# A change to a kernel

A Trainium2 kernel in raw Bass. Each change is traced through the code before it is run; then its result is given, and at the end why.

## The inputs

From the reference program:

~~~python
D_MODEL = 1024
BATCH = 1
SEQ = 256
DEPTH = 1
N_MIXERS = 2
ATT_HEADS = 8
ATT_HEAD_DIM = D_MODEL // ATT_HEADS
MOBA_BLOCK = 256
MOBA_TOPK = 3
MOBA_QUERY_CHUNK = 32
MLSTM_HEADS = 8
MLSTM_DV = D_MODEL // MLSTM_HEADS
MLSTM_DQK = MLSTM_DV // 2
MLSTM_CHUNK = 64
GATE_SOFTCAP = 15.0
D_FF = 4 * D_MODEL
RMS_EPS = 1e-6
N_ATTN_LAYERS = (DEPTH + N_MIXERS - 1) // N_MIXERS
N_MLSTM_LAYERS = DEPTH // N_MIXERS
DEPTH_2 = 2
N_A_LAYERS = DEPTH_2 // 2
N_B_LAYERS = DEPTH_2 - N_A_LAYERS
HGRN_EXPAND = 128
HGRN_HEADS = D_MODEL // HGRN_EXPAND
HGRN_DK = HGRN_EXPAND
HGRN_DV = D_MODEL // HGRN_HEADS
HGRN_D_KEY = HGRN_HEADS * HGRN_DK
HGRN_D_VAL = HGRN_HEADS * HGRN_DV
HGRN_CHUNK = 64
NSA_HEADS = 16
NSA_KV_HEADS = 4
NSA_GROUP = NSA_HEADS // NSA_KV_HEADS
NSA_HEAD_DIM = D_MODEL // NSA_HEADS
NSA_Q_WIDTH = NSA_HEADS * NSA_HEAD_DIM
N_BRANCH = 3
CMP_BLOCK = 32
CMP_STRIDE = 16
CMP_HIDDEN = 256
SEL_BLOCK = 64
N_SELECT = 16
WINDOW = 512
Q_BLOCK = 128
ROPE_THETA = 10000.0
def setup_inputs(seed=0):
    out = dict(first_inputs(seed))
    for name, value in second_inputs(seed + 1).items():
        if name != "x":
            out[name + "_2"] = value
    return out
def setup_inputs(seed=0):
    import zlib
    import numpy as np
    out = dict(_drawn_inputs(seed))
    spreads = {}
    factors = {'ada_b_2': 3.36,
     'norm_mix_2': 8.0,
     'norm_ffn_2': 8.0,
     'hgrn_out_norm_2': 8.0,
     'kv_ada_b_2': 8.0,
     'kv_norm_2': 28.311,
     'nsa_k_norm_2': 28.271,
     'cmp_pos_2': 34.426,
     'nsa_q_norm_2': 28.24}
    for name, (base, spread) in spreads.items():
        noise = np.random.default_rng([zlib.crc32(name.encode()), seed]).standard_normal(out[name].shape)
        drawn = base * np.exp(spread * noise) if base else spread * noise
        out[name] = __import__('jax').numpy.asarray(drawn.astype(out[name].dtype))
    for name, factor in factors.items():
        out[name] = (out[name] * factor).astype(out[name].dtype)
    return out
~~~

## The kernel

This version passes the check below. Parts that the changes do not touch are left out, as marked.

~~~python
from contextlib import ExitStack
import numpy as np
import concourse.bass as bass
from concourse import mybir
F32 = mybir.dt.float32
F32R = mybir.dt.float32r
BF16 = mybir.dt.bfloat16
ALU = mybir.AluOpType
ACT = mybir.ActivationFunctionType
AX = mybir.AxisListType.X
P = 128
T = 256
TT = T // P
D = 1024
KD = D // P
# ... lines 16 to 29 left out
Q_QKV = 0
Q_WO = Q_QKV + N_QKV
Q_FF1 = Q_WO + N_ACC
Q_HIN = Q_FF1 + N_FF1
Q_HOUT = Q_HIN + N_HIN
Q_F2A = Q_HOUT + N_ACC
# ... lines 36 to 105 left out
def build(nc, a, out):
    with ExitStack() as ctx:
        def sb(name, shape, dt=F32):
            return ctx.enter_context(nc.sbuf_tensor(name, shape, dt))
        def sem(name):
            return ctx.enter_context(nc.semaphore(name))
        raw = sb("raw", [P, 4, 2048])
        whi = sb("whi", [P, 4, 2048], F32R)
        wlo = sb("wlo", [P, 4, 2048], F32R)
# ... lines 115 to 133 left out
        zrow = sb("zrow", [1, 512], BF16)
        identb = sb("identb", [P, P], BF16)
        causb = sb("causb", [P, 384], BF16)
        AR = 16592
        arena = sb("arena", [P, AR])
        psum = ctx.enter_context(nc.psum_tensor("psum", [P, 8, 512], F32))
# ... lines 140 to 151 left out
        xf = area(AR - 2048, KD, T)
# ... lines 153 to 231 left out
        raw_full = [sem(f"raw_full{s}") for s in range(4)]
        hi_ready = [sem(f"hi_ready{s}") for s in range(4)]
        lo_ready = [sem(f"lo_ready{s}") for s in range(4)]
        used = [sem(f"used{s}") for s in range(4)]
        ada_full = [sem(f"ada_full{s}") for s in range(2)]
# ... lines 237 to 243 stand in the diff
        aff_ready = sem("aff_ready")
        p_sq, p_rstd, p_res = [sem("p_" + s) for s in ("sq", "rstd", "res")]
        evac_a, evac_d = sem("evac_a"), sem("evac_d")
        acc_done, acc_half = sem("acc_done"), sem("acc_half")
        half_hi, half_lo = sem("half_hi"), sem("half_lo")
        act_done, gate_done, h_turned, h_sq, h_hi, h_lo = [sem(s) for s in ("act_done", "gate_done", "h_turned", "h_sq", "h_hi", "h_lo")]
        bg_turned, bg_saved = sem("bg_turned"), sem("bg_saved")
        a_qk, a_qks, a_s, a_m, a_e, a_pt, a_pts, a_o, a_os = [sem("a_" + s) for s in ("qk", "qks", "s", "m", "e", "pt", "pts", "o", "os")]
        t_turned, t_hi, t_x = sem("t_turned"), sem("t_hi"), sem("t_x")
        lev_in, dist_in, bias_ready = sem("lev_in"), sem("dist_in"), sem("bias_ready")
        g_d, g_f = sem("g_d"), sem("g_f")
        r_qk, r_qks, r_e, r_ee, r_z, r_k, r_s, r_am, r_o, r_os = [
            sem("r_" + s) for s in ("qk", "qks", "e", "ee", "z", "k", "s", "am", "o", "os")]
        r_k7, r_c, r_cs = sem("r_k7"), sem("r_c"), sem("r_cs")
        g_hi, g_lo, ml_ready = sem("g_hi"), sem("g_lo"), sem("ml_ready")
        r_ms, r_rs, r_n = sem("r_ms"), sem("r_rs"), sem("r_n")
        nsa_in, norms_in = sem("nsa_in"), sem("norms_in")
        dve, actc, poolc = sem("dve_chain"), sem("act_chain"), sem("pool_chain")
        k_ = {n: sem("k_" + n) for n in ("even", "evens", "wgh", "wgl", "flat", "hid", "hidst", "hidT", "hids", "kc", "kcs", "sq", "rs", "kcd", "kct", "kcts",
                                         "vb", "vbs", "krope", "kT", "kTs", "g", "gts", "gT", "gs", "gm", "qsq", "ksq", "qT", "qTs", "qr0", "qr1", "qrT", "qrTs",
                                         "cs", "cm", "ce", "cp", "cT", "cTs", "co", "cos", "tables", "clear", "free", "mask")}
        w_s, w_m, w_e, w_pt, w_pts, w_o, w_os, w_sum, v_one = [sem("w_" + s) for s in ("s", "m", "e", "pt", "pts", "o", "os", "sum", "one")]
        out_done = sem("out_done")
# ... lines 267 to 274 left out
        def turn_half(en, chain, dst, x, tab, n, tmp):
# ... lines 276 to 281 left out
            chain(en.tensor_tensor(d1, d1, tmp, ALU.subtract))
# ... lines 283 to 293 left out
        def _(sp):
            def free_slot(s, n):
                if isinstance(n, int) and n == Q_CMP + 1:
                    sp.wait_ge(used[s], n)
                elif not isinstance(n, int) or n > 0:
                    wait(sp, hi_ready[s], n)
                    wait(sp, lo_ready[s], n)
            def wide(w, s, n, nb, width=512):
                free_slot(s, n)
                v = w.rearrange("(h kt p) n -> h p kt n", h=2, p=P)[s % 2]
                dst = raw[:, s, 0:4 * width].rearrange("p (k n) -> p k n", k=4)
                sp.dma_start(dst, v[:, :, bass.ds(nb * width, width)]).then_inc(raw_full[s], 32)
            def deep(w, s, n, g, kt=2):
                free_slot(s, n)
                v = w.rearrange("(r p) n -> p r n", p=P)
                dst = raw[:, s, 0:kt * D].rearrange("p (k n) -> p k n", k=kt)
                sp.dma_start(dst, v[:, bass.ds(g * kt, kt), :]).then_inc(raw_full[s], 32)
            def gated(w, s, n, fb):
                free_slot(s, n)
                v = w.rearrange("(h kt p) n -> h p kt n", h=2, p=P)[s % 2]
                dst = raw[:, s, :].rearrange("p (k n) -> p k n", k=4)
                sp.dma_start(dst[:, :, 0:256], v[:, :, bass.ds(fb * 256, 256)]).then_inc(raw_full[s], 16)
                sp.dma_start(dst[:, :, 256:512], v[:, :, bass.ds(fb * 256 + FFN, 256)]).then_inc(raw_full[s], 16)
            def pair(w, s, n, c0, c1):
                free_slot(s, n)
                v = w.rearrange("(h kt p) n -> h p kt n", h=2, p=P)[s % 2]
                dst = raw[:, s, :].rearrange("p (k n) -> p k n", k=4)
                sp.dma_start(dst[:, :, 0:256], v[:, :, bass.ds(c0, 256)]).then_inc(raw_full[s], 16)
                sp.dma_start(dst[:, :, 256:512], v[:, :, bass.ds(c1, 256)]).then_inc(raw_full[s], 16)
            def ada(w, half, m, nb):
                if not isinstance(m, int) or m > 0:
                    sp.wait_ge(ada_used[half], m)
                dst = adaw[:, half, :].rearrange("p (c k) -> p c k", c=2)
                sp.dma_start(dst, w.rearrange("(c p) k -> p c k", p=P)[:, bass.ds(nb * 4 + 2 * half, 2), :]).then_inc(ada_full[half], 16)
            def ada_block(m, half):
# ... lines 329 to 342 stand in the diff
            sp.dma_start(crow[:], a["c_2"][0].partition_broadcast(P)).then_inc(c_in, 16)
            wide(w, 3, 0, 1)
            sp.dma_start(small[:], a["k_small"]).then_inc(consts_in, 16)
            sp.dma_start(dist, a["k_dist"]).then_inc(dist_in, 16)
            for t in range(1, N_QKV + 1):
                for s in range(4):
                    if t < N_QKV:
                        wide(w, s, t + Q_QKV, 2 * t + s // 2)
# ... lines 351 to 362 left out
            for s in (0, 1):
                wide(up, s, Q_FF1, 0)
            def mlp1(t, m=None, more=None):
                if m is None:
                    deep(dn, 2, t + Q_FF1, 2 * t)
                    deep(dn, 3, t + Q_FF1, 2 * t + 1)
                wide(up, 0, t + Q_FF1 + 1, t + 1)
                if m is not None:
                    ada(a["ada_w_2"][m], 0, t + more, t + more - 6 * m)
                    ada(a["ada_w_2"][m], 1, t + more, t + more - 6 * m)
                wide(up, 1, t + Q_FF1 + 1, t + 1)
                if m is not None:
                    deep(dn, 2, t + Q_FF1, 2 * t)
                    deep(dn, 3, t + Q_FF1, 2 * t + 1)
# ... lines 377 to 382 left out
            with sp.Fori(4, N_FF1 - 1) as t:
# ... lines 384 to 417 left out
            sp.wait_ge(r_c, HH)
            for half in range(2):
                ada_block(A_HOUT, half)
            mlp2(0, Q_F2A, 0, (a["ada_w_2"][2], A_F2A, A_F2A - M_L2), first=True)
            with sp.Fori(M_KV - A_F2A, M_L3 - A_F2A) as t:
                mlp2(0, Q_F2A, t, (a["kv_ada_w_2"], t + A_F2A, t - (M_KV - A_F2A)))
            with sp.Fori(M_L3 - A_F2A, N_FF2 - 1) as t:
                mlp2(0, Q_F2A, t, (a["ada_w_2"][3], t + A_F2A, t - (M_L3 - A_F2A)))
            w = a["nsa_w_q_2"][0]
            wide(w, 0, Q_NQ, 0)
            for half in range(2):
                ada_block(M_END - 1, half)
            wide(w, 1, Q_NQ, 0)
            mlp2(0, Q_F2A, 10, last=True)
            for s in (2, 3):
                wide(w, s, Q_NQ, 1)
            w = a["nsa_w_kv_2"]
            for s in (0, 1):
                wide(w, s, Q_KVA, 0)
# ... lines 437 to 440 left out
            for s, n in ((2, Q_KVB), (3, Q_KVB), (0, Q_CMP), (1, Q_CMP)):
                free_slot(s, n)
                j, half = (0, s - 2) if s > 1 else (1, s)
                sp.dma_start(raw[:, s, :].rearrange("p (k n) -> p k n", k=8),
                             a["cmp_w1_2"][j].rearrange("(g k p) n -> g p k n", g=2, p=P)[half]).then_inc(raw_full[s], 32)
# ... lines 446 to 451 left out
            with sp.Fori(1, 10) as t:
# ... lines 453 to 455 left out
            for i in range(TT):
                for f in range(2):
                    c = slice(512 * f, 512 * f + 512)
                    sp.wait_ge(p_res, 10 + 2 * i + f + 1)
                    sp.dma_start(out[0].rearrange("(i p) d -> p i d", p=P)[:, i, c], res[:, i, c]).then_inc(out_done, 16)
            sp.wait_ge(out_done, 64)
        @block.gpsimd
# ... lines 463 to 468 stand in the diff
            def rsqrt(src, dst, tmp, n, mean, done):
                chain(gp.tensor_scalar(tmp, src, mean, EPS, ALU.mult, ALU.add))
                gp.tensor_tensor(dst, tmp, n, ALU.pow).then_inc(done, 1)
            def norm(j, i):
                pool.wait_ge(n_sq, 2 * j + i + 1)
# ... lines 474 to 486 left out
            with nc.allow_non_contiguous_dma(reason="one column"):
                gp.dma_start(onb, a["hgrn_out_norm_2"][0].rearrange("(p o) -> p o", o=1)).then_inc(norms_in, 16)
            gp.dma_start(gain_b[:], a["norm_mix_post"][0].partition_broadcast(P)).then_inc(gain_in, 16)
# ... lines 490 to 493 left out
            gp.dma_start(gain_b[:], a["norm_ffn_post"][0].partition_broadcast(P)).then_inc(gain_in, 16)
# ... lines 495 to 498 left out
            gp.dma_start(lev, a["k_levels"]).then_inc(lev_in, 16)
            pool.wait_ge(n_x, 12)
            gp.memset(am[0], 0.0)
            gp.memset(am[1], 0.0).then_inc(pool_set, 1)
            pool.wait_ge(ada_used[0], A_HOUT)
            pool.wait_ge(ada_used[1], A_HOUT)
            for n in range(2 * HH):
# ... lines 506 to 514 left out
                if i == 0:
                    gp.tensor_tensor(ke7[h % 2], ee[0][:, NL, :], kT, ALU.mult).then_inc(r_k7, 1)
# ... lines 517 to 520 left out
            with nc.allow_non_contiguous_dma(reason="small operands"):
                gp.dma_start(knb[:, 0:3, :], a["nsa_k_norm_2"].rearrange("j d -> (j d)").partition_broadcast(P)
                             .rearrange("p (j d) -> p j d", d=DN)).then_inc(norms_in, 16)
                gp.dma_start(knb[:, 3, :], a["nsa_q_norm_2"][0].partition_broadcast(P)).then_inc(norms_in, 16)
                gp.dma_start(wgs, a["nsa_w_q_2"][0].rearrange("(k p) n -> p k n", p=P)[:, :, D:D + 48]).then_inc(nsa_in, 16)
# ... lines 526 to 538 left out
            pool.wait_ge(n_x, 24)
            gp.dma_start(w2s, a["cmp_w2_2"].rearrange("j (h p) d -> p j h d", p=P)).then_inc(nsa_in, 16)
            gp.dma_start(selv.rearrange("p j n -> p (j n)"), a["k_select"]).then_inc(nsa_in, 16)
            gp.tensor_tensor(kcg, knb[:, 0, :], knb[:, 3, :], ALU.mult).then_inc(k_["clear"], 1)
# ... lines 543 to 548 left out
            gp.tensor_tensor(nqr[:, 1], nqr[:, 1], nst[:, 112:128].unsqueeze(2).to_broadcast([P, NH, DN]), ALU.mult).then_inc(k_["qr1"], 1)
# ... lines 550 to 563 left out
            gp.memset(vaug[:, :, :, :, DN:DN + 1].rearrange("p i b h o -> p (i b h) o"), 1.0).then_inc(v_one, 1)
# ... lines 565 to 571 left out
            gp.memset(hidt, 0.0).then_inc(k_["clear"], 1)
            pool.wait_ge(k_["sq"], 3)
            rsqrt(nst[0:60, 160:161], nst[0:60, 161:162], nst[0:60, 162:163], mhalf[0:60, 0:1], 1.0 / DN, k_["rs"])
            for u in range(UNITS):
# ... lines 576 to 582 left out
                gp.tensor_tensor(o, o, og2[u % 2], ALU.add).then_inc(w_sum, 1)
            norms(5)
        @block.scalar
        def _(act):
# ... lines 587 to 589 left out
            def split(s, n, width=2048):
                act.wait_ge(raw_full[s], 32 * n + (32 - 32 * unsent[s]))
                if not isinstance(n, int) or n > 0:
                    act.wait_ge(used[s], n)
                if isinstance(n, int) and n == Q_HOUT:
                    act.wait_ge(norms_in, 16)
                    sc.mul(whi[:, s, :], raw[:, s, :], onb).then_inc(hi_ready[s], 1)
                else:
                    sc.copy(whi[:, s, 0:width], raw[:, s, 0:width]).then_inc(hi_ready[s], 1)
            def split_halves(n, u):
                act.wait_ge(raw_full[0], 32 * n + (32 - 32 * unsent[0]))
                act.wait_ge(used[0], n)
                sc.copy(whi[:, 0, 0:1024], raw[:, 0, 0:1024]).then_inc(half_hi, 1)
                sc.copy(whi[:, 0, 1024:2048], raw[:, 0, 1024:2048]).then_inc(hi_ready[0], 1)
# ... lines 604 to 606 left out
            def norm_high(k, i):
                for g in range(2):
                    act.wait_ge(n_affine, 4 * k + 2 * i + g - 3)
                    c = slice(i * P, (i + 1) * P)
                    sc.copy(xhi[:, 4 * g:4 * g + 4, c], xf[:, 4 * g:4 * g + 4, c]).then_inc(n_hi, 1)
            def post(k, i):
                if i == 0:
                    act.wait_ge(acc_done, k + 1)
                else:
                    act.wait_ge(used[3], ACC_END[k] + 1)
                sc.activation(junk[:, i, :], psum[:, 2 * i:2 * i + 2, :].rearrange("p b n -> p (b n)"), ACT.Square,
                              accum_out=stat[:, 36 + i:37 + i]).then_inc(p_sq, 1)
            def turn_high(k, b):
                act.wait_ge(t_turned, 4 * k + b + 1)
                sc.copy(xhi[:, 2 * b:2 * b + 2, :], psum[:, 4 + b, :].rearrange("p (k t) -> p k t", k=2)).then_inc(t_hi, 1)
            def turn(k):
                for b in range(4):
                    turn_high(k, b)
            def evac(n, p, dst):
# ... lines 626 to 646 stand in the diff
                act.wait_ge(x_in[i], 16)
                sc.activation(y[:, i, :], res[:, i, :], ACT.Square, accum_out=ss[:, i:i + 1]).then_inc(n_sq, 1)
            act.wait_ge(c_in, 16)
            sc.activation(crow[:], crow[:], ACT.Silu).then_inc(c_ready, 1)
            act.wait_ge(dist_in, 16)
            act.wait_ge(consts_in, 16)
            sc.copy(distb, dist[:, 0:384])
            sc.copy(causb[:], dist[:, 384:768])
            sc.copy(identb[:], ident)
            for h in range(H1):
                ins = sc.mul(slopeb[:, h, :], ident, 2.0 ** -(8.0 * (h + 1) / H1))
            ins.then_inc(bias_ready, 1)
            act.wait_ge(bias_ready, 1)
            with act.Fori(0, N_QKV) as t:
                for p in range(2):
                    split(2 * p, t + 1)
                    act.wait_ge(used[2 * p + 1], t + (Q_QKV + 1))
# ... lines 664 to 666 left out
            for h in range(H1 + 1):
                if h < H1:
# ... lines 669 to 672 left out
                    sc.copy(qkT[:, h % 2, T:2 * T], psum[:, h % 2, T:2 * T]).then_inc(a_qks, 1)
# ... lines 674 to 683 left out
            split(0, Q_FF1)
            split(1, Q_FF1)
            post(0, 0)
            norm_high(1, 0)
            post(0, 1)
            norm_square(1, 0)
            norm_high(1, 1)
# ... lines 691 to 697 stand in the diff
                for i in range(TT):
                    act.wait_ge(n_rstd, 2 + i + 1)
                    sc.activation(relu[:, i, :], psum[:, (0 if first else 4) + i, :], ACT.Relu, scale=rstd[:, i:i + 1]).then_inc(act_done, 1)
                split(1, t + (Q_FF1 + 1))
                split(2, t + Q_FF1)
                for b in range(2):
# ... lines 704 to 707 left out
                    if last and b == 1:
                        act.wait_ge(used[3], t + Q_FF1)
                    sc.copy(hhi[:, 2 * b:2 * b + 2, :], sq[:, 2 * b:2 * b + 2, :]).then_inc(h_hi, 1)
                split(3, t + Q_FF1)
# ... lines 712 to 736 left out
            def qk_save(h):
# ... lines 738 to 740 left out
                sc.copy(qkTh[h % 2].rearrange("p j t -> p (j t)"), psum[:, 6, :]).then_inc(r_qks, 1)
# ... lines 742 to 750 left out
            for t, sec in enumerate(HIN_ORDER):
                last = t == N_HIN - 1
                for p in range(2):
# ... lines 754 to 760 left out
                    if p == 0 and t == 2:
                        act.wait_ge(g_d, 1)
                        sc.copy(g0hi, hin[:, 1, :, 0:DK]).then_inc(g_hi, 1)
# ... lines 764 to 767 left out
                if t == 0:
                    act.wait_ge(lev_in, 16)
                    act.wait_ge(h_lo, 2 * N_FF1)
                    act.wait_ge(used[3], Q_HIN)
                    sc.copy(MLr, ML[:, 0:NL + 1, :].rearrange("p l t -> p (l t)"))
                    sc.copy(MLx, ML[:, NL + 1, :]).then_inc(ml_ready, 1)
            act.wait_ge(used[3], Q_HOUT)
            def gates_high(b):
                sc.copy(ghi[:, :, b * 256:(b + 1) * 256], hin[:, 1, :, b * 256:(b + 1) * 256]).then_inc(g_hi, 1)
            def cross_save(h):
                act.wait_ge(r_c, h + 1)
                wait(act, r_o, h)
                sc.copy(am[h % 2][:, 2, :], psum[:, 7, 0:P]).then_inc(r_cs, 1)
            def out_save(h):
# ... lines 782 to 787 left out
                sc.copy(hin[:, 0, :, h * DK:(h + 1) * DK],
# ... lines 789 to 810 left out
            split(0, Q_F2A)
            turn_high(1, 3)
            def up_starts(q0, k, j):
                split(1, q0)
                norm_square(j, 0)
                norm_square(j, 1)
                norm_high(k, 0)
                norm_high(k, 1)
# ... lines 819 to 825 stand in the diff
                for i in range(TT):
                    sc.activation(sil[:, i, :], psum[:, (0 if first else 4) + i, 0:256], ACT.Silu).then_inc(act_done, 1)
                if not last:
                    split(1, t + (q0 + 1), nxt)
                    split(2, t + q0, 1024)
# ... lines 831 to 835 left out
                sc.copy(hhi[:, h0:h0 + 2, :], psum[:, 6, :].rearrange("p (k t) -> p k t", k=2)).then_inc(h_hi, 1)
                if not last:
                    split(3, t + q0, 1024)
            mlp2(0, Q_F2A, HT_F2A, first=True)
            with act.Fori(1, N_FF2 - 1) as t:
                mlp2(t, Q_F2A, HT_F2A)
            mlp2(N_FF2 - 1, Q_F2A, HT_F2A, end=True)
# ... lines 843 to 847 left out
            sc.copy(wgh[:, :, 0:48], wgs).then_inc(k_["wgh"], 1)
# ... lines 849 to 855 left out
            sc.copy(gT[0:48, :], psum[0:48, 4, 0:T]).then_inc(k_["gts"], 1)
# ... lines 857 to 861 left out
            act.wait_ge(used[3], Q_NQ + 1)
# ... lines 863 to 868 left out
            act.wait_ge(n_x, 24)
            sc.copy(maskb, cst("cmask").rearrange("p (i c) -> p i c", i=TT)).then_inc(k_["mask"], 1)
# ... lines 871 to 882 left out
            sc.copy(kt2.rearrange("p j h m -> p j (h m)"), psum[:, 4:6, :]).then_inc(k_["evens"], 1)
# ... lines 884 to 890 left out
            act.wait_ge(used[1], Q_KVB + 1)
            sc.copy(vaug[:, 0, :, :, 0:DN].rearrange("p b h d -> p (b h) d"), psum[:, 0, :].rearrange("p (x d) -> p x d", d=DN)).then_inc(evac_a, 1)
# ... lines 893 to 911 left out
            for s in (2, 3):
                act.nop().then_inc(hi_ready[s], 1)
                unsent[s] = 1
            for s in range(4):
                act.nop().then_inc(hi_ready[s], 1)
            def weights_save(u):
# ... lines 918 to 921 left out
                sc.copy(pT2[u % 2], psum[:, bank:bank + 2, 0:384]).then_inc(w_pts, 1)
            for w in range(1, UNITS + 1):
# ... lines 924 to 926 left out
                if w == 1:
                    act.wait_ge(k_["hidT"], 1)
                    sc.copy(hid, psum[:, 7, 0:256].rearrange("p (h c) -> p h c", h=2)[:, :, 0:124]).then_inc(k_["hids"], 1)
                elif w in (2, 3, 4, 5):
                    if w == 2:
                        act.wait_ge(raw_full[0], 32 * Q_NOUT + 32 - 32 * unsent[0])
                        act.wait_ge(used[0], Q_NOUT)
                    c = slice(512 * (w - 2), 512 * (w - 1))
                    ins = sc.copy(whi[:, 0, c], raw[:, 0, c])
                    if w == 5:
                        ins.then_inc(hi_ready[0], 1)
# ... lines 938 to 940 left out
                elif w == 14:
                    act.wait_ge(k_["cT"], 1)
                    sc.copy(pcT.rearrange("p j t -> p (j t)"), psum[:, 7, :]).then_inc(k_["cTs"], 1)
# ... lines 944 to 957 left out
        def _(v):
            ve = nc.vector
            chain = Chain(v, dve)
            def split(s, n, width=2048):
                v.wait_ge(hi_ready[s], n + 1)
                if isinstance(n, int) and n == Q_HOUT:
                    v.wait_ge(norms_in, 16)
                    ve.scalar_tensor_tensor(wlo[:, s, :], raw[:, s, :], onb, whi[:, s, :].bitcast(F32), ALU.mult,
                                            ALU.subtract).then_inc(lo_ready[s], 1)
                else:
                    ve.tensor_tensor(wlo[:, s, 0:width], raw[:, s, 0:width], whi[:, s, 0:width].bitcast(F32),
                                     ALU.subtract).then_inc(lo_ready[s], 1)
            def split_halves(n, u):
                v.wait_ge(half_hi, u)
                ve.tensor_tensor(wlo[:, 0, 0:1024], raw[:, 0, 0:1024], whi[:, 0, 0:1024].bitcast(F32), ALU.subtract).then_inc(half_lo, 1)
                v.wait_ge(hi_ready[0], n + 1)
                ve.tensor_tensor(wlo[:, 0, 1024:2048], raw[:, 0, 1024:2048], whi[:, 0, 1024:2048].bitcast(F32),
                                 ALU.subtract).then_inc(lo_ready[0], 1)
# ... lines 976 to 982 left out
            def mods(key, gain, upto, n=24):
# ... lines 984 to 986 left out
                v.wait_ge(vec_in, 16)
# ... lines 988 to 1013 left out
            def low(k, i, g):
                v.wait_ge(n_hi, 4 * k + 2 * i + g + 1)
                c = slice(i * P, (i + 1) * P)
                ve.tensor_tensor(xlo[:, 4 * g:4 * g + 4, c], xf[:, 4 * g:4 * g + 4, c],
                                 xhi[:, 4 * g:4 * g + 4, c].bitcast(F32), ALU.subtract).then_inc(n_x, 1)
            def turn_low(k, b):
                v.wait_ge(t_hi, 4 * k + b + 1)
                ve.tensor_tensor(xlo[:, 2 * b:2 * b + 2, :], psum[:, 4 + b, :].rearrange("p (k t) -> p k t", k=2),
                                 xhi[:, 2 * b:2 * b + 2, :].bitcast(F32), ALU.subtract).then_inc(t_x, 1)
# ... lines 1023 to 1025 left out
            def evac(n, p, dst):
                v.wait_ge(used[2 * p + 1], n + 1)
                ve.tensor_copy(dst, psum[:, 2 * p + 1, 0:dst.shape[-1]]).then_inc(evac_d, 1)
            def gained(k, i):
# ... lines 1030 to 1032 left out
                else:
                    v.wait_ge(used[3], ACC_END[k] + 1)
# ... lines 1035 to 1037 left out
            def gated_half(k, i, f, slot=3):
# ... lines 1039 to 1043 left out
                else:
                    v.wait_ge(used[slot], ACC_END[k] + 1)
# ... lines 1046 to 1056 left out
                else:
                    gated_half(k, i, 0)
                    added(i, 0, 1)
                    gated_half(k, i, 1)
                    added(i, 1, 2).then_inc(p_res, 1)
# ... lines 1062 to 1084 stand in the diff
            def qkv_step(t, first=False, last=False):
                def evac_scaled(p):
                    v.wait_ge(used[2 * p + 1], t + (Q_QKV + 1))
                    v.wait_ge(n_rstd, 2)
                    ve.tensor_scalar(qkv[:, 1, bass.ds(t * 1024 + p * 512, 512)], psum[:, 2 * p + 1, :], rstd[:, 1:2], None,
# ... lines 1090 to 1145 left out
            split(0, Q_FF1)
            split(1, Q_FF1)
            residual(0, 0)
            normed_tile(1, 1, 0, False)
            residual(0, 1)
# ... lines 1151 to 1157 stand in the diff
                    ada(m, 0)
                    ada(m, 1)
                split(1, t + (Q_FF1 + 1))
                if more is not None:
                    ada(more, 0)
                    ada(more, 1)
                split(2, t + Q_FF1)
                for b in range(2):
                    v.wait_ge(h_hi, 2 * t + b + 1)
                    ve.tensor_tensor(hlo[:, 2 * b:2 * b + 2, :], sq[:, 2 * b:2 * b + 2, :],
                                     hhi[:, 2 * b:2 * b + 2, :].bitcast(F32), ALU.subtract).then_inc(h_lo, 1)
                split(3, t + Q_FF1)
# ... lines 1170 to 1172 left out
            mlp1(3, A_MORE - 1, more=A_MORE)
# ... lines 1174 to 1196 left out
            for t, sec in enumerate(HIN_ORDER):
# ... lines 1198 to 1214 left out
                if t == 1:
                    v.wait_ge(g_f, 1)
                    ve.scalar_tensor_tensor(hin[:, 1, :, :].rearrange("p i n -> p (i n)"), hin[:, 1, :, :].rearrange("p i n -> p (i n)"),
                                            0.0, tmp.rearrange("p i n -> p (i n)"), ALU.min, ALU.subtract).then_inc(g_d, 1)
                elif t == 2:
                    v.wait_ge(g_hi, 1)
                    ve.tensor_tensor(g0lo, hin[:, 1, :, 0:DK], g0hi.bitcast(F32), ALU.subtract).then_inc(g_lo, 1)
            def gates_low(b):
                v.wait_ge(g_hi, b + 2)
                ve.tensor_tensor(glo[:, :, b * 256:(b + 1) * 256], hin[:, 1, :, b * 256:(b + 1) * 256],
                                 ghi[:, :, b * 256:(b + 1) * 256].bitcast(F32), ALU.subtract).then_inc(g_lo, 1)
# ... lines 1226 to 1270 left out
            split(0, Q_F2A)
# ... lines 1272 to 1276 left out
            def split_one(n, c):
                if c == 0:
                    v.wait_ge(hi_ready[1], n + 1)
                w = slice(1024 * c, 1024 * c + 1024)
                ins = ve.tensor_tensor(wlo[:, 1, w], raw[:, 1, w], whi[:, 1, w].bitcast(F32), ALU.subtract)
                if c == 1:
                    ins.then_inc(lo_ready[1], 1)
# ... lines 1284 to 1292 left out
                norm_scale(j, 1)
                normed_tile(k, j, 1)
                gate_save(g, 2)
            up_starts(Q_F2A, 3, 3, 1, A_HOUT)
            def mlp2(t, q0, hb, gb, m=None, first=False, nxt=2048, last=False, end=False):
# ... lines 1298 to 1304 stand in the diff
                    ada(m, 1 if end else 0)
                for i in range(TT):
                    v.wait_ge(act_done, 2 * t + (gb + 16 + i + 1))
                    ve.tensor_tensor(gat[:, i, :], sil[:, i, :], psum[:, (0 if first else 4) + i, 256:512], ALU.mult).then_inc(gate_done, 1)
                if m is not None and not end and not first:
# ... lines 1310 to 1321 left out
                ve.tensor_tensor(hlo[:, h0:h0 + 2, :], psum[:, 6, :].rearrange("p (k t) -> p k t", k=2),
                                 hhi[:, h0:h0 + 2, :].bitcast(F32), ALU.subtract).then_inc(h_lo, 1)
                if not last:
                    split(3, t + q0, 1024)
            mlp2(0, Q_F2A, HT_F2A, 0, A_F2A, first=True)
            mlp2(1, Q_F2A, HT_F2A, 0, 1 + A_F2A)
            with v.Fori(2, N_FF2 - 1) as t:
                mlp2(t, Q_F2A, HT_F2A, 0, t + A_F2A)
            mlp2(N_FF2 - 1, Q_F2A, HT_F2A, 0, M_END - 1, end=True)
# ... lines 1331 to 1343 left out
            ve.tensor_tensor(wgl[:, :, 0:48], wgs, wgh[:, :, 0:48].bitcast(F32), ALU.subtract).then_inc(k_["wgl"], 1)
# ... lines 1345 to 1389 left out
            v.wait_ge(used[1], Q_KVB + 1)
# ... lines 1391 to 1403 left out
            for s in (2, 3):
                v.nop().then_inc(lo_ready[s], 1)
            for s in range(4):
                v.nop().then_inc(lo_ready[s], 1)
# ... lines 1408 to 1421 left out
            def compressed(w):
# ... lines 1423 to 1447 left out
                elif w == 8:
                    ve.tensor_tensor(pc, pc, ng.unsqueeze(2).to_broadcast([P, TT * NH, 16]), ALU.subtract).then_inc(k_["cm"], 1)
# ... lines 1450 to 1501 left out
        def _(pe):
            te = nc.tensor
            def mm(dst, lhsT, rhs, start=True, stop=True, open_=False):
                return te.matmul(dst, lhsT, rhs, start=start, stop=stop, skip_group_check=open_)
# ... lines 1506 to 1521 left out
            def keep(n, bank):
                for _ in range(n):
                    mm(psum[:, bank, 0:384], identb[:], causb[:])
# ... lines 1525 to 1533 left out
            def item_ready(s, n):
                pe.wait_ge(lo_ready[s], n + 1)
            def project(n, g, width=512, fresh=None, between=None):
                for p in range(2):
# ... lines 1538 to 1540 left out
                    for half in range(2):
                        s = 2 * p + half
                        item_ready(s, n)
                        for i in range(TT):
                            if fresh is not None and p == 0:
                                pe.wait_ge(n_x, 4 * fresh + 2 * i + half + 1)
# ... lines 1547 to 1549 left out
            def project_part(n, p, half, i, width=512):
# ... lines 1551 to 1555 left out
                if i == TT - 1:
                    ins.then_inc(used[s], 1)
                return ins
            def project_tiles(n, j, fresh, width=512):
# ... lines 1560 to 1562 left out
                for i in range(TT):
                    for half in range(2):
                        item_ready(half, n)
                        pe.wait_ge(n_x, 4 * fresh + 2 * i + half + 1)
# ... lines 1567 to 1573 left out
            def accumulate(n, turned, gated=None, late=None, next_norm=None, early_high=False, second=None):
                def part(s, i):
# ... lines 1576 to 1582 left out
                    if i == 1:
                        ins.then_inc(used[s], 1)
                if early_high:
                    pe.wait_ge(hi_ready[0], n + 1)
                    for low in (False, True):
                        for i in range(TT):
# ... lines 1589 to 1592 left out
                            for f in range(2):
                                for k in range(2):
                                    o = psum[:, 2 * i + f, :]
                                    xh, xl = [x[:, k, i * P:(i + 1) * P] for x in (xhi, xlo)]
                                    wh, wl = [w[:, 0, k * D + f * 512:k * D + f * 512 + 512] for w in (whi, wlo)]
                                    if low:
                                        ins = mm(o, xh, wl, False, False)
                                    else:
                                        mm(o, xh, wh, k == 0, False)
                                        mm(o, xl, wh, False, False)
                    ins.then_inc(used[0], 1)
# ... lines 1604 to 1616 left out
                for i in range(TT):
                    for f in range(2):
                        for s in (2, 3):
# ... lines 1620 to 1627 left out
                            if i == 1 and f == 1:
                                ins.then_inc(used[s], 1)
                            elif s == 3:
                                ins.then_inc(acc_done if f else acc_half, 1)
            def gate(key, k, bank=4):
                pe.wait_ge(aff_ready, ("order", 0, 1, "kv", 2, 3).index(key))
                wait(pe, bg_saved, k)
                for kt in range(KD):
                    c = LCOL[key] + 16 + kt
                    ins = mm(psum[:, bank + kt // 4, (kt % 4) * P:(kt % 4 + 1) * P], adacol[:, c:c + 1].to_broadcast([P, P]), ident)
                ins.then_inc(bg_turned, 1)
            def open_acc():
# ... lines 1640 to 1651 stand in the diff
                    for i in range(TT):
                        for k in (2 * c, 2 * c + 1):
                            kt = 4 * half + k
                            ins = three(psum[:, i, :], xhi[:, kt, i * P:(i + 1) * P], xlo[:, kt, i * P:(i + 1) * P],
                                        half, k * 512, 512, kt == 0, kt == KD - 1)
                ins.then_inc(used[half], 1)
            for half in range(2):
                item_ready(2 + half, Q_QKV)
                for i in range(TT):
                    project_part(Q_QKV, 1, half, i)
            pe.wait_ge(consts_in, 16)
            with pe.Fori(1, N_QKV) as t:
                project(t + Q_QKV, 2 * t)
# ... lines 1665 to 1667 left out
            for h in range(H1 + 3):
# ... lines 1669 to 1676 left out
                if 1 <= h <= H1:
# ... lines 1678 to 1682 left out
                    mm(psum[:, 2 + g % 2, 0:384], slopeb[:, g, :], distb, True, False, True)
                    mm(psum[:, 2 + g % 2, 0:P], x[:, 0:P], x[:, T:T + P], False, False, True)
                    mm(psum[:, 2 + g % 2, P:384], x[:, P:T], x[:, T:2 * T], False, True, True).then_inc(a_s, 1)
# ... lines 1686 to 1693 left out
                if 3 <= h:
# ... lines 1695 to 1702 left out
                    mm(o[:, P:T], pT1[:, g % 2, T:384], vv[:, 1, :], False, True).then_inc(a_o, 1)
# ... lines 1704 to 1706 left out
            def up_part(n, s, i, bank):
# ... lines 1708 to 1711 left out
                if i == 1:
                    ins.then_inc(used[s], 1)
            def up_tiles(n, j, fresh, gated=None, gates=0):
# ... lines 1715 to 1721 left out
                for i in range(TT):
                    for s in range(2):
                        item_ready(s, n)
                        pe.wait_ge(n_x, 4 * fresh + 2 * i + s + 1)
# ... lines 1726 to 1728 left out
            def up_halves(n, u):
                for c in range(2):
                    if c == 0:
                        pe.wait_ge(half_lo, u)
                    else:
                        item_ready(0, n)
                    for i in range(TT):
                        for k in (2 * c, 2 * c + 1):
                            ins = three(psum[:, 4 + i, :], xhi[:, k, i * P:(i + 1) * P], xlo[:, k, i * P:(i + 1) * P],
                                        0, k * 512, 512, k == 0, False)
                ins.then_inc(used[0], 1)
# ... lines 1740 to 1744 left out
            def last_down(n, kts, h0=0, slots=(2, 3)):
                for i in range(TT):
                    for f in range(2):
                        for j, s in enumerate(slots):
# ... lines 1749 to 1754 left out
                            if i == 1 and f == 1:
                                ins.then_inc(used[s], 1)
                            elif j == 1:
                                ins.then_inc(acc_done if f else acc_half, 1)
            def down(n, kts, slots=(2, 3)):
                for s in slots:
# ... lines 1761 to 1767 left out
                    ins.then_inc(used[s], 1)
            def hidden1(t):
                pe.wait_ge(act_done, 2 * t + 2)
                for b in range(2):
                    for q in range(2):
                        for i in range(TT):
                            kt = 2 * b + q
# ... lines 1775 to 1781 stand in the diff
            def step1(t, begun=False):
                if not begun:
                    up(t + Q_FF1)
                pe.wait_ge(h_lo, 2 * t)
                down(t + (Q_FF1 - 1), 2)
# ... lines 1787 to 1791 left out
            up(Q_FF1 + t)
            pe.wait_ge(h_lo, 2 * t)
            down(Q_FF1 + t - 1, 2, slots=(2,))
            hidden1(t)
            down(Q_FF1 + t - 1, 2, slots=(3,))
            pe.wait_ge(h_lo, 2 * t + 2)
            last_down(Q_FF1 + t, 2)
# ... lines 1799 to 1807 left out
            def exponents(n):
# ... lines 1809 to 1815 left out
                for c0, m in parts:
                    for j in range(2):
                        x = (ghi, glo)[j][:, i, h * DK:(h + 1) * DK] if h else (g0hi, g0lo)[j][:, i, :]
                        ins = mm(e[:, c0:c0 + m.shape[-1]], x, m, j == 0, j == 1)
# ... lines 1820 to 1845 left out
            def cross(h):
# ... lines 1847 to 1849 left out
                mm(psum[:, 7, 0:P], ke7[h % 2], qe[1][h % 2][:, NL, :]).then_inc(r_c, 1)
            def outputs(h):
# ... lines 1852 to 1855 left out
                mm(psum[:, 7, P:2 * P], x[:, 0, :], hin[:, 2, 0, c])
                mm(psum[:, 7, 2 * P:3 * P], x[:, 1, :], hin[:, 2, 1, c], True, False)
                mm(psum[:, 7, 2 * P:3 * P], x[:, 2, :], hin[:, 2, 0, c], False, True).then_inc(r_o, 1)
# ... lines 1859 to 1884 left out
            def mlp2(q0, hb, gb, j, fresh, gated, gates, more=False):
                def step(t, begun=False):
                    if not begun:
                        up(t + q0)
                    pe.wait_ge(h_lo, t + hb)
# ... lines 1890 to 1896 stand in the diff
                open_acc()
                step(1, True)
                with pe.Fori(2, N_FF2 - 1) as t:
                    step(t)
                t = N_FF2 - 1
# ... lines 1902 to 1907 left out
                if more:
# ... lines 1909 to 1911 left out
            mlp2(Q_F2A, HT_F2A, 0, 3, 3, 1, 1, True)
            keep(28, 6)
            norm(4, 0)
            keep(12, 6)
            for i in range(TT):
                for half in range(2):
                    item_ready(half, Q_NQ)
                    pe.wait_ge(n_x, 16 + 2 * i + half + 1)
# ... lines 1920 to 1924 left out
            for k in range(KD):
                for n, (w, x) in enumerate(((wgh, xhi), (wgh, xlo), (wgl, xhi))):
                    ins = mm(psum[:, 4, 0:T], w[:, k, :], x[:, k, :], k == 0 and n == 0, k == KD - 1 and n == 2)
# ... lines 1928 to 1940 left out
            for i in range(TT):
                for half in range(2):
                    item_ready(half, Q_KVA)
                    pe.wait_ge(n_x, 20 + 2 * i + half + 1)
# ... lines 1945 to 2008 left out
            for s, n in ((2, Q_KVB), (3, Q_KVB), (0, Q_CMP), (1, Q_CMP)):
                pe.wait_ge(raw_full[s], 32 * n + 32)
            pe.wait_ge(k_["flat"], 1)
            pe.wait_ge(k_["kTs"], 1)
            for k in range(16):
                for j in range(2):
# ... lines 2015 to 2017 left out
                    if k % 8 == 7:
                        ins.then_inc(used[s], 1)
            pe.wait_ge(used[1], Q_CMP + 1)
            for s in (2, 3):
                pe.nop().then_inc(used[s], 1)
# ... lines 2023 to 2138 left out
~~~

## The check

Each version is built for the chip and then run in the instruction-level simulator with its race detector on. The run must end, and the outputs must be finite and agree with the reference within bounds. A version can fail by a data race, a semaphore race, a deadlock, NaN or inf, wrong values, a read of memory that it has not written, or a refusal by the build. The simulator fills memory that was never written with NaN and refuses most reads of bytes that still belong to an earlier tile. The race detector takes semaphore waits and drains, with what follows from them, as order. Queue order serves between TensorE's matmuls and transposes, except in the row-tile case below; on another engine it does not order a compute instruction's write after an earlier compute instruction's read, whatever the distance. It also counts as data races, when nothing orders them, two engines on one PSUM bank and 32-partition quadrant, reads included; two matmuls from different row tiles of one tiling mode into one bank and quadrant; and two Pool instructions in which different Q7 cores both read or both write the same 16 partitions, the cores being counted from each operand's start partition. A wait on an engine's compute instruction covers its earlier compute instructions. Most reads of SBUF or PSUM bytes last written under another tensor's name are refused, padding included.

## Change 1, to the kernel above

~~~diff
--- before.py
+++ after.py
@@ -237,7 +237,7 @@
         ada_used = [sem(f"ada_used{s}") for s in range(2)]
         c_in = sem("c_in")
         consts_in, x_in, vec_in = sem("consts_in"), [sem(f"x_in{i}") for i in range(TT)], sem("vec_in")
-        xt_in, first_in = [sem(f"xt_in{h}") for h in range(2)], sem("first_in")
+        xt_in, first_in = [sem(f"xt_in{h}") for h in range(2)], [sem(f"first_in{s}") for s in range(2)]
         c_ready, pool_set = sem("c_ready"), sem("pool_set")
         gain_in = sem("gain_in")
         n_sq, n_rstd, n_y, n_turned, n_affine, n_hi, n_x = [sem("n_" + s) for s in ("sq", "rstd", "y", "turned", "affine", "hi", "x")]
@@ -329,14 +329,13 @@
                 w, m0 = (a["kv_ada_w_2"], M_KV) if M_KV <= m < M_L3 else (a["ada_w_2"][m // 6 if m < M_KV else 3], 6 * (m // 6) if m < M_KV else M_L3)
                 ada(w, half, m, m - m0)
             w = a["attn_w_qkv"][0]
-            w0 = w.rearrange("(h c k p) n -> h c p k n", h=2, c=2, p=P)[0]
-            for c in range(2):
-                sp.dma_start(raw[:, 0, 1024 * c:1024 * c + 1024].rearrange("p (k n) -> p k n", k=2),
-                             w0[c][:, :, 0:512]).then_inc(raw_full[0] if c else first_in, 32 if c else 16)
-                if c == 0:
-                    sp.dma_start(xf[:, 0:4, :], a["x_turned"][:, 0:4, :]).then_inc(xt_in[0], 16)
-            wide(w, 1, 0, 0)
-            sp.dma_start(xf[:, 4:8, :], a["x_turned"][:, 4:8, :]).then_inc(xt_in[1], 16)
+            quarters = w.rearrange("(h c k p) n -> h c p k n", h=2, c=2, p=P)
+            for s in range(2):
+                for c in range(2):
+                    sp.dma_start(raw[:, s, 1024 * c:1024 * c + 1024].rearrange("p (k n) -> p k n", k=2),
+                                 quarters[s][c][:, :, 0:512]).then_inc(raw_full[s] if c else first_in[s], 32 if c else 16)
+                    if c == 0:
+                        sp.dma_start(xf[:, 4 * s:4 * s + 4, :], a["x_turned"][:, 4 * s:4 * s + 4, :]).then_inc(xt_in[s], 16)
             wide(w, 2, 0, 1)
             for i in range(TT):
                 sp.dma_start(res[:, i, :], a["x"][0].rearrange("(i p) d -> p i d", p=P)[:, i, :]).then_inc(x_in[i], 16)
@@ -463,6 +462,8 @@
         def _(pool):
             gp = nc.gpsimd
             chain = Chain(pool, poolc)
+            gp.memset(identb[:], 1.0)
+            gp.memset(causb[:], 1.0)
             gp.memset(mhalf, -0.5)
             chain(gp.memset(zrow[:], 0.0))
             pool.nop().then_inc(pool_set, 1)
@@ -626,21 +627,23 @@
                 act.wait_ge(used[2 * p + 1], n + 1)
                 sc.copy(dst, psum[:, 2 * p, 0:dst.shape[-1]]).then_inc(evac_a, 1)
             sc.dma_start(cols[:], a["columns"]).then_inc(vec_in, 16)
-            def first_high(g):
-                act.wait_ge(xt_in[g], 16)
-                for q in range(4):
+            def first_high(g, c):
+                for q in (2 * c, 2 * c + 1):
                     kt = 4 * g + q
                     ins = sc.mul(xhi[:, kt, :], xf[:, kt, :], vcol[:, kt:kt + 1])
-                    if q % 2:
-                        ins.then_inc(n_hi, 1)
-            act.wait_ge(first_in, 16)
-            sc.copy(whi[:, 0, 0:1024], raw[:, 0, 0:1024]).then_inc(half_hi, 1)
-            act.wait_ge(vec_in, 16)
-            first_high(0)
-            act.wait_ge(raw_full[0], 32)
-            sc.copy(whi[:, 0, 1024:2048], raw[:, 0, 1024:2048]).then_inc(hi_ready[0], 1)
-            split(1, Q_QKV)
-            first_high(1)
+                ins.then_inc(n_hi, 1)
+            for s in range(2):
+                act.wait_ge(first_in[s], 16)
+                sc.copy(whi[:, s, 0:1024], raw[:, s, 0:1024]).then_inc(half_hi, 1)
+                act.wait_ge(vec_in, 16)
+                act.wait_ge(xt_in[s], 16)
+                first_high(s, 0)
+                if s == 0:
+                    first_high(s, 1)
+                act.wait_ge(raw_full[s], 32)
+                sc.copy(whi[:, s, 1024:2048], raw[:, s, 1024:2048]).then_inc(hi_ready[s], 1)
+                if s == 1:
+                    first_high(s, 1)
             for s in (2, 3):
                 split(s, Q_QKV)
             for i in range(TT):
@@ -691,7 +694,7 @@
             norm_square(1, 1)
             def mlp1(t, first=False, last=False):
                 if first:
-                    split_halves(t + (Q_FF1 + 1), 2)
+                    split_halves(t + (Q_FF1 + 1), 3)
                 else:
                     split(0, t + (Q_FF1 + 1))
                 act.wait_ge(used[1], t + (Q_FF1 + 1))
@@ -819,7 +822,7 @@
             up_starts(Q_F2A, 3, 3)
             def mlp2(t, q0, hb, first=False, nxt=2048, last=False, end=False):
                 if first:
-                    split_halves(t + (q0 + 1), 3 if q0 == Q_F2A else 4)
+                    split_halves(t + (q0 + 1), 4 if q0 == Q_F2A else 5)
                 elif not last:
                     split(0, t + (q0 + 1), nxt)
                 act.wait_ge(used[1], t + (q0 + 1))
@@ -1062,23 +1065,21 @@
             def gate_save(k, bank=4):
                 v.wait_ge(bg_turned, k + 1)
                 ve.tensor_copy(gain_b[:, :], psum[:, bank:bank + 2, :].rearrange("p b n -> p (b n)")).then_inc(bg_saved, 1)
-            def first_low(g):
-                for q in range(4):
+            def first_low(g, c):
+                v.wait_ge(n_hi, 2 * g + c + 1)
+                for q in (2 * c, 2 * c + 1):
                     kt = 4 * g + q
-                    if q % 2 == 0:
-                        v.wait_ge(n_hi, 2 * g + q // 2 + 1)
                     ins = ve.scalar_tensor_tensor(xlo[:, kt, :], xf[:, kt, :], vcol[:, kt:kt + 1], xhi[:, kt, :].bitcast(F32),
                                                   ALU.mult, ALU.subtract)
-                    if q % 2:
-                        ins.then_inc(n_x, 1)
-            v.wait_ge(half_hi, 1)
-            ve.tensor_tensor(wlo[:, 0, 0:1024], raw[:, 0, 0:1024], whi[:, 0, 0:1024].bitcast(F32), ALU.subtract).then_inc(half_lo, 1)
-            first_low(0)
-            v.wait_ge(hi_ready[0], 1)
-            ve.tensor_tensor(wlo[:, 0, 1024:2048], raw[:, 0, 1024:2048], whi[:, 0, 1024:2048].bitcast(F32),
-                             ALU.subtract).then_inc(lo_ready[0], 1)
-            split(1, Q_QKV)
-            first_low(1)
+                ins.then_inc(n_x, 1)
+            for s in range(2):
+                v.wait_ge(half_hi, s + 1)
+                ve.tensor_tensor(wlo[:, s, 0:1024], raw[:, s, 0:1024], whi[:, s, 0:1024].bitcast(F32), ALU.subtract).then_inc(half_lo, 1)
+                first_low(s, 0)
+                v.wait_ge(hi_ready[s], 1)
+                ve.tensor_tensor(wlo[:, s, 1024:2048], raw[:, s, 1024:2048], whi[:, s, 1024:2048].bitcast(F32),
+                                 ALU.subtract).then_inc(lo_ready[s], 1)
+                first_low(s, 1)
             for s in (2, 3):
                 split(s, Q_QKV)
             v.wait_ge(c_ready, 1)
@@ -1151,7 +1152,7 @@
             normed_tile(1, 1, 1, False)
             def mlp1(t, m=None, more=None, first=False):
                 if first:
-                    split_halves(t + (Q_FF1 + 1), 2)
+                    split_halves(t + (Q_FF1 + 1), 3)
                 else:
                     split(0, t + (Q_FF1 + 1))
                 if m is not None:
@@ -1298,7 +1299,7 @@
                 if m is not None and end:
                     ada(m, 0)
                 if first:
-                    split_halves(t + (q0 + 1), 3 if q0 == Q_F2A else 4)
+                    split_halves(t + (q0 + 1), 4 if q0 == Q_F2A else 5)
                 elif not last:
                     split(0, t + (q0 + 1), nxt)
                 if m is not None:
@@ -1640,12 +1641,11 @@
                 for b in range(4):
                     mm(psum[:, b, :], zrow[0:1, 0:P], zrow[0:1, :], True, False, True)
             pe.wait_ge(pool_set, 1)
-            for _ in range(10):
-                mm(psum[:, 6, :], zrow[0:1, 0:P], zrow[0:1, :])
+            keep(26, 6)
             for half in range(2):
                 for c in range(2):
-                    if half == 0 and c == 0:
-                        pe.wait_ge(half_lo, 1)
+                    if c == 0:
+                        pe.wait_ge(half_lo, half + 1)
                     else:
                         item_ready(half, Q_QKV)
                     pe.wait_ge(n_x, 2 * half + c + 1)
@@ -1775,7 +1775,7 @@
                             ins = te.transpose(psum[:, 6 + b, q * T + i * P:q * T + (i + 1) * P], relu[:, i, kt * P:(kt + 1) * P], ident)
                     ins.then_inc(h_turned, 1)
             up_tiles(Q_FF1, 1, 1)
-            up_halves(Q_FF1 + 1, 2)
+            up_halves(Q_FF1 + 1, 3)
             hidden1(0)
             up(Q_FF1 + 1, (1,))
             open_acc()
@@ -1890,7 +1890,7 @@
                     down(t + (q0 - 1), 1)
                     mlp2_hidden(t, gb)
                 up_tiles(q0, j, fresh, gated, gates)
-                up_halves(q0 + 1, 3 if more else 4)
+                up_halves(q0 + 1, 4 if more else 5)
                 mlp2_hidden(0, gb)
                 up(q0 + 1, (1,))
                 pe.wait_ge(bg_saved, gates + 1)
~~~

### Trace

1. The hunks, in the diff's order.
 - Semaphores: `first_in` becomes a list of two.
 - SP: slots 0 and 1 of `raw` are both loaded in halves of 1024 columns, each first half followed by a quarter-set of `xf`; `raw_full[s]`, `first_in[s]` and `xt_in[s]` are raised.
 - Pool: two memsets of 1.0, into `identb` and `causb`, ahead of `mhalf`, `zrow` and `pool_set`.
 - ACT: `first_high(g, c)` makes two `kt` per call; slots 0 and 1 are both split in halves, touching `whi`, `xhi`, `half_hi`, `hi_ready`, `n_hi`.
 - ACT, two hunks: `split_halves` targets become 3, then 4 or 5.
 - DVE: `first_low(g, c)` and the halved low splits of both slots, touching `wlo`, `xlo`, `half_lo`, `lo_ready`, `n_x`.
 - DVE, two hunks: the same target shift.
 - PE: the ten `zrow` matmuls become `keep(26, 6)`, which reads `identb` and `causb` and writes bank 6; the first projection waits on `half_lo` for both halves.
 - PE, two hunks: `up_halves` targets become 3, then 4 or 5.

2. Semaphore list and SP loads. For s=0, c=0 the DMA fills `raw[:, 0, 0:1024]` and raises `first_in[0]` by 16; c=1 fills columns 1024 to 2048 and raises `raw_full[0]` by 32. For s=1 the same happens on slot 1. Formerly `wide(w, 1, 0, 0)` gave `raw_full[1]` 32, so its total per fill is unchanged and later waits of `32 * n + 32` keep their meaning. `quarters[s][c]` takes rows of half s, k-tiles 2c and 2c+1; as `k n` with n=512 those are columns 1024c onward, the layout `wide` produced. One DMA is in flight on each of these semaphores for this fill. Does anything read slot 1's first half having waited on `raw_full[1]` alone? ACT waits `first_in[s]` before the first copy and `raw_full[s]` before the second; DVE follows `half_hi` and `hi_ready`. The refill by `free_slot(1, 1)` waits `hi_ready[1]` and `lo_ready[1]`, whose increments sit on the last half's instruction, and a wait covers earlier ones of that engine. That closes.

3. ACT and DVE counts. ACT order: half copy s=0 (`half_hi` 1), `first_high(0,0)` (`n_hi` 1), `first_high(0,1)` (2), second half (`hi_ready[0]` 1), half copy s=1 (`half_hi` 2), `first_high(1,0)` (3), second half (`hi_ready[1]` 1), `first_high(1,1)` (4). DVE waits in turn: `half_hi` 1, `n_hi` 1, `hi_ready[0]` 1, `n_hi` 2, `half_hi` 2, `n_hi` 3, `hi_ready[1]` 1, `n_hi` 4. None of ACT's waits here is on DVE, so there is no cycle. `n_hi` and `n_x` end at 4, as before, so `low` with `4 * k + 2 * i + g + 1` starting at k=1 stands.

4. PE counts. half=0: `half_lo` 1 and `n_x` 1, then `lo_ready[0]` 1 and `n_x` 2. half=1: `half_lo` 2 and `n_x` 3, then `lo_ready[1]` 1 and `n_x` 4. DVE raises `half_lo` to 2 before `n_x` 3. The k loop uses k=0,1 at c=0, matching columns 0 to 1024 and `kt` 4 and 5 for half 1. All operands are written before they are read.

5. Shifted targets. `half_hi` and `half_lo` now count two early increments rather than one. The first `split_halves` raises them to 3, the next to 4, and 5 is for `q0` other than `Q_F2A`. ACT's own argument `u` is unused in its printed body; DVE waits `half_hi` at 3, 4 and 5, and PE waits `half_lo` at 3, 4 and 5, in `up_halves`. All six places moved by one. That closes.

6. Bank 6 and legality of `keep(26, 6)`. `mm(psum[:, bank, 0:384], identb[:], causb[:])` takes bf16 [128,128] and [128,384] from SBUF and writes 384 fp32 columns, within a 2 KiB bank. Default start and stop are true, so each is its own group. The result is a dummy. The operands hold 1.0, so nothing is NaN.

7. Is the Pool write of `identb` and `causb` ordered before PE's read? The memsets precede `chain(gp.memset(zrow[:], 0.0))`, then `pool.nop().then_inc(pool_set, 1)`. The Trainium skill warns that an increment on a nop is no completion signal, but the body of `Chain` is left out, and the wait on the chained memset would cover the earlier Pool memsets. PE has `pe.wait_ge(pool_set, 1)`. The write-to-read side rests on that chain, as it already did for `zrow`.

8. Who writes those bytes next? ACT: `sc.copy(causb[:], dist[:, 384:768])` and `sc.copy(identb[:], ident)`. Is ACT held until PE's 26 matmuls have read them? ACT's waits before these copies are, in order: `first_in[0]`, `vec_in`, `xt_in[0]`, `raw_full[0]`, the same for s=1, then `raw_full[2]` and `raw_full[3]` inside `split` with n=0, which skips the `used` wait, then `x_in[i]`, `c_in`, `dist_in`, `consts_in`. Every one is raised by a DMA.

9. Could those DMAs follow PE transitively? `vec_in` comes from ACT's own queue. The rest are issued by SP; `free_slot` with n=0 takes neither branch, and `wide(w, 2, 0, 1)`, the `res` loads, `crow`, `wide(w, 3, 0, 1)`, `small` and `dist` come with no printed wait on `used`, `lo_ready` or anything from PE. So no chain leads from `keep` to ACT's copies. In the old version the warm-up read only `zrow`, which ACT does not rewrite in the printed lines, and PE's reads of `identb` and `causb` came after the copies, so the question did not arise.

10. The same holds for Pool against ACT: `pool_set` is waited for by PE, and no printed ACT wait before the copies names `pool_set` or the Pool chain. The memset of 1.0 and ACT's copy write the same bytes with no order. On a late Pool the true identity would even be overwritten with ones.

11. Is the gap in time a defence? ACT's copies come after megabyte loads and several activations, so the values will probably be right in practice. The Trainium skill describes the engines as independent processors that only semaphores order. The check's detector goes by waits, not distance. Lines 587 to 589 at the head of the ACT block are left out, but they precede its helper definitions, and no printed line there gives an order.

12. Ranking. The counts, the halved loads and the matmul operands hold. What remains is certain on every schedule: ACT's write of `causb` and `identb` is unordered with PE's warm-up reads and with Pool's memsets. It is met early, before the attention starts. The forecast is a data race in SBUF on those two tensors.

Verdict before the run: it fails with a data race (chance of passing: 8 in 100).

### Result

The version failed with a data race.

~~~text
RaceCondition: Single-core race (core 0)
WRITE(causb) without proper synchronization with prior op READ(causb) which is PE instruction #26, but this WRITE is only synchronized with PE instructions through #0.
Prior Instruction I-3554 :  PE Matmult out=[dt.float32@psum_set+3072:[[4096, 128], [1, 384]]] in=[dt.bfloat16@causb_set:[[384, 128], [1, 384]], dt.bfloat16@identb_set:[[128, 128], [1, 128]]] start_tensor_calc=True stop_tensor_calc=True tile_size=(128, 128) tile_position=(0, 0) 
Current Instruction I-975 : ACT TensorCopy out=[dt.bfloat16@causb_set:[[384, 128], [1, 384]]] in=[dt.float32@arena_set+8320:[[16592, 128], [1, 384]]] 
~~~

## Trying a fix

Steps 8 and 9 found this fault: the WRITE is ACT's I-975 on `causb`, the READ is PE instruction #26, I-3554, the last matmul of `keep(26, 6)`. ACT needs a wait on PE; `used[0]` at 1 covers both tensors and, through `pool_set`, step 10's Pool memsets.

~~~diff
--- before.py
+++ after.py
@@ -655,4 +655,5 @@
             act.wait_ge(consts_in, 16)
             sc.copy(distb, dist[:, 0:384])
+            act.wait_ge(used[0], 1)
             sc.copy(causb[:], dist[:, 384:768])
             sc.copy(identb[:], ident)
~~~

PE raises `used[0]` to 1 after `keep(26, 6)`, so both copies follow all 26 reads and, behind them, the Pool memsets. No cycle arises: that increment needs only `lo_ready[0]` and `n_x` 2, which rest on earlier ACT work. No count changes. The remaining risk is the left-out body of `Chain`, on which Pool's order before PE rests, or a second fault that the first one hid. Chance of passing: 88 in 100.

The patched version passed the check.

The run confirms that `act.wait_ge(used[0], 1)` removes the reported race, and the check found no second fault; the patched version was not run on a chip. The patch cures the fault. The wait is wider than needed: both copies also wait for PE's first half-0 projection, where an increment on the last `keep` matmul would do. The forecast's "needs only `lo_ready[0]` and `n_x` 2" is false: PE first waits for `pool_set` and `half_lo` too. Neither closes a cycle: no printed Pool line before `pool_set` waits on ACT, and `half_lo` 1 needs only ACT's first half copy.

## Why change 1 failed

The deciding rule is the check's: a write after another engine's read needs a wait that leads back to the reader, and distance in time does not count. Before the change these lines needed none, because the warm-up read `zrow`, which no printed line of ACT writes.

On a chip the reported pair spoils only dummy products in bank 6. The Trainium skill's page on the architecture calls unsynced concurrent access a real hazard; a late Pool memset could replace the true constants, likely rare, not run.

The trace in hindsight. The forecast before the run was right, and steps 8 and 9 decided it. Step 1 is false in "a quarter-set of `xf`": each load moves `4 * s:4 * s + 4`, four of KD = 8, so half. The recounts in steps 3 to 5 hold: `half_hi` and `half_lo` stand at 2 after the opening splits, and targets 3, 4 and 5 follow in six places. Step 7 rested on the left-out `Chain`, and step 11 on unseen opening lines; the message settles the latter with "through #0". Step 10's Pool race is not named by the message; in the patched version the same wait orders it through PE, as far as `Chain` orders Pool before `pool_set`.

To carry over. When a warm-up starts reading buffers that another engine fills later, check that waits, directly or through other engines, order the fill after those reads and after the writes of the placeholder values.
